# A change to a kernel

A Trainium2 kernel in raw Bass. Each change is traced through the code before it is run; then its result is given, and at the end why.

## The inputs

From the reference program:

~~~python
D_MODEL = 1024
BATCH = 1
SEQ = 512
DEPTH = 1
MEM_LEN = 256
POOL_WINDOWS = (2, 4, 8, 16)
POOL_GROUPS = 4
POOL_GROUP_DIM = D_MODEL // 8
POOL_DIM = POOL_GROUPS * POOL_GROUP_DIM
MLA_HEADS = 8
QK_NOPE_DIM = 128
QK_ROPE_DIM = 64
V_HEAD_DIM = 128
Q_LORA_RANK = 384
KV_LORA_RANK = 256
MLA_V_DIM = MLA_HEADS * V_HEAD_DIM
ROPE_THETA = 10000.0
Q_BLOCK = 128
XATTN_HEADS = 4
XATTN_HEAD_DIM = 128
XATTN_DIM = XATTN_HEADS * XATTN_HEAD_DIM
N_BRANCHES = 3
IN_SPLIT_SIZES = (POOL_DIM, Q_LORA_RANK, KV_LORA_RANK, QK_ROPE_DIM, XATTN_DIM, N_BRANCHES * D_MODEL)
D_IN = sum(IN_SPLIT_SIZES)
N_GROUPS = 4
EXPERTS_PER_GROUP = 8
N_EXPERTS = N_GROUPS * EXPERTS_PER_GROUP
TOP_K = 2
D_EXPERT = D_MODEL // 4
MOE_BLOCK = 128
RMS_EPS = 1e-6
NEG_INF = -1e30
DEPTH_2 = 2
HEAD_DIM = 64
A_Q_HEADS = 8
A_KV_HEADS = 2
WINDOW = 128
B_HEADS = 8
WIN_ROWS = 8
WIN_COLS = 16
QCOLS = 16
KCOLS = QCOLS + WIN_COLS
C_Q_HEADS = 8
C_KV_HEADS = 2
A_Q = A_Q_HEADS * HEAD_DIM
BRANCH_WIDTH = A_Q
def setup_inputs(seed=0):
    out = dict(first_inputs(seed))
    for name, value in second_inputs(seed + 1).items():
        if name != "x":
            out[name + "_2"] = value
    return out
def setup_inputs(seed=0):
    import zlib
    import numpy as np
    out = dict(_drawn_inputs(seed))
    spreads = {}
    factors = {'gate_b': 3.481,
     'q_norm_g': 3.494,
     'mem_norm_g': 3.924,
     'b_router_group': 5.914,
     'b_router_expert': 4.364,
     'ffn1_norm_2': 4.73,
     'mix_norm_2': 8.0,
     'sink_a_2': 8.0,
     'rpb_b_2': 6.037,
     'qnorm_c_2': 8.0,
     'knorm_c_2': 8.0,
     'ffn2_norm_2': 4.974,
     'final_norm_2': 2.728}
    for name, (base, spread) in spreads.items():
        noise = np.random.default_rng([zlib.crc32(name.encode()), seed]).standard_normal(out[name].shape)
        drawn = base * np.exp(spread * noise) if base else spread * noise
        out[name] = __import__('jax').numpy.asarray(drawn.astype(out[name].dtype))
    for name, factor in factors.items():
        out[name] = (out[name] * factor).astype(out[name].dtype)
    return out
~~~

## The kernel

This version passes the check below. Parts that the changes do not touch are left out, as marked.

~~~python
import math
from contextlib import ExitStack, contextmanager
import numpy as np
import concourse.bass as bass
from concourse import mybir
F32 = mybir.dt.float32
F32R = mybir.dt.float32r
I32 = mybir.dt.int32
ALU = mybir.AluOpType
ACT = mybir.ActivationFunctionType
AX = mybir.AxisListType
P = 128
D = 1024
DC = D // P
SEQ = 512
META = 16
L = SEQ + META
# ... lines 18 to 20 left out
N_ACC = 4
EPS = 1e-6
# ... lines 23 to 30 left out
EXPERTS = 32
# ... lines 32 to 65 left out
class Tally:
# ... lines 67 to 76 left out
    def next(self, name, k=1):
        self.n[name] = self.n.get(name, 0) + k
        return self.now(name)
# ... lines 80 to 84 left out
    def acc(self, b=None):
        if b is None:
            b, self.turn = self.turn, (self.turn + 1) % N_ACC
# ... lines 88 to 92 left out
        before = dict(self.n)
# ... lines 94 to 119 left out
LAYER_LOOP = dict(panel=188, acc0=57, acc1=52, acc2=59, acc3=78, gate=24, h=24, hid=44, layer=1, merged=8, normed=24, q=10, raw=16, squares=5,
# ... lines 121 to 129 left out
    def __init__(self, M, scores, lo, hi, turns, values, scale, mode="plain", table=None, head=None,
                 opens=False, closes=False, to=None, sink=None):
        self.M, self.scores, self.lo, self.hi, self.turns, self.values = M, scores, lo, hi, turns, values
        self.scale, self.mode, self.table, self.head = scale, mode, table, head
# ... lines 134 to 151 left out
def build(nc, mem, x, meta, positions, tables, g1, g2, tab, w8, w11, wexp, y, rows_in, rows_out):
# ... lines 153 to 157 left out
    with ctx:
        X = sb("X", [P, DC, L])
# ... lines 160 to 163 left out
        merged = sb("merged", [P, DC, L])
# ... lines 165 to 187 left out
        ps = ctx.enter_context(nc.psum_tensor("ps", [P, 2 * N_ACC, BANK], F32))
# ... lines 189 to 207 left out
        acc_full = [sem(f"acc_full{i}") for i in range(N_ACC)]
        acc_free = [sem(f"acc_free{i}") for i in range(N_ACC)]
        src_ready = sem("src_ready")
        squares = sem("squares")
# ... lines 212 to 393 left out
        def last_squares(c):
            return merged[:, c, :] if c else kb[:, 0, :]
# ... lines 396 to 399 left out
        def _(pe):
# ... lines 401 to 451 left out
            def attention(steps):
                pe.wait_ge(q_ready, T.next("q"))
                def scores(t):
# ... lines 455 to 458 left out
                    for i, (lhs, rhs, col) in enumerate(s.scores):
                        ins = pe.matmul(out[0:s.M, col:col + rhs.shape[-1]], lhs, rhs,
                                        start=col not in seen, stop=last_of[col] == i)
                        seen.add(col)
# ... lines 463 to 720 left out
            for b in range(N_ACC):
# ... lines 722 to 732 left out
            for b in range(N_ACC):
# ... lines 734 to 741 left out
            for c in range(DC):
                pe.wait_ge(squares, 2 * DC + c + 1)
                ins = pe.matmul(ps[:, 2 * b, 0:SEQ], ones, last_squares(c)[:, META:L], start=c == 0, stop=c == DC - 1)
# ... lines 745 to 771 left out
            def mixer():
                ready = normed()
                tiles = token_tiles(True)
                for kind in "abc":
# ... lines 776 to 792 left out
                    else:
                        def head_sums():
                            pe.wait_ge(squares, T.next("squares"))
# ... lines 796 to 800 left out
                        def query_sums(j):
                            pe.wait_ge(squares, T.next("squares"))
# ... lines 803 to 832 left out
            T.next("squares", 3 * DC)
# ... lines 834 to 839 left out
        def _(act):
# ... lines 841 to 845 left out
            def full(b=None):
                b, k = T.acc(b)
                act.wait_ge(acc_full[b], k)
                return b, k
# ... lines 850 to 856 left out
            def norm(n, n_squares=0, src=None, of=D, to_h=False, to=None):
                if n_squares:
                    act.wait_ge(src_ready, T.next("src"))
                    for c in range(n_squares):
                        act.activation(merged[:, c, 0:n], src(c), ACT.Square).then_inc(squares, 1)
# ... lines 862 to 867 left out
            def attention(steps):
                act_of = {}
                def exps(t):
# ... lines 871 to 874 left out
                    top, total = stat[0:s.M, 0, at:at + 1], stat[0:s.M, 1, at:at + 1]
                    out = s_sb[0:s.M, at, s.lo:s.hi + (s.sink is not None)]
                    if s.mode == "plain":
                        act.activation(out, acc_flat(b)[0:s.M, s.lo:s.hi], ACT.Exp, bias=top,
                                       scale=s.scale, accum_out=total).then_inc(acc_free[b], 1)
                    else:
                        act.activation(out, out, ACT.Exp, bias=top,
                                       accum_out=total).then_inc(exp_done, 1)
# ... lines 883 to 896 left out
            def paired_attention(pairs, shape):
                base, turned = T.now("p_max"), T.now("p_turned")
                def exp(t, h):
# ... lines 900 to 903 left out
                    top, total = top_of(t, h)[0:s.M], total_of(t, h)[0:s.M]
                    out = slot_of(shape, t, h)[0:s.M, 0:s.n + (s.sink is not None)]
                    if shape.wide:
                        act.activation(out, scores_of(shape, t, h)[0:s.M, 0:s.n], ACT.Exp, bias=top,
                                       scale=root_of(t, h)[0:s.M], accum_out=total).then_inc(p_exp, 1)
                    else:
                        act.activation(out, out, ACT.Exp, bias=top, scale=-1.0, accum_out=total).then_inc(p_exp, 1)
# ... lines 911 to 962 left out
            norm(SEQ, DC, lambda c: X[:, c, META:L], to_h=True)
# ... lines 964 to 970 left out
            act.wait_ge(src_ready, T.next("src"))
# ... lines 972 to 1007 left out
            act.drain().then_inc(h_rows_ready, 1)
# ... lines 1009 to 1054 left out
            for b in range(N_ACC):
# ... lines 1056 to 1058 left out
            def high_part(d):
                act.wait_ge(normed_chunk, T.next("normed"))
                act.activation(h_hi[:, d, :], t32[:, 2 * (d % 2), :], ACT.Copy).then_inc(normed_hi, 1)
            def sum_root():
                b, k = full()
                act.activation(as_acc(t32[:, 1, :], L), acc(b, L), ACT.Sqrt, scale=1.0 / D).then_inc(acc_free[b], 1)
            def ffn():
                for g in range(GROUPS):
# ... lines 1067 to 1071 left out
                        act.wait_ge(acc_free[b], k + 1)
                        act.activation(s_sb[:, j, 0:L], s_sb[:, j, 0:L], ACT.Silu).then_inc(silu_ready, 1)
                        last_of_panel(then=then)
                    unit(0, first=g == 0)
                    with T.loop(act, UNITS // 2 - 1, **FFN_IN):
                        unit(1)
                        unit(0)
                    unit(1)
                    unit(0, WIDE)
                    if g < GROUPS - 1:
                        with T.loop(act, 3, first=2, **FFN_OUT):
                            several(2, WIDE)
                        several(2)
                    else:
                        for d in range(DC):
                            if d == DC - 2:
                                T.turn = 0
                            last_of_panel(2 + d % 2 if d < DC - 2 else None, WIDE if d < DC - 2 else PANEL)
                            high_part(d)
            def mixer(layer):
                for kind in "abc":
                    if kind != "b":
                        at = COLUMNS["cos_" + kind][0]
                        act.dma_start(flat(cs[:, :, :]), tables[:, at:at + 2 * L]).then_inc(table_in, 16)
                    if kind == "b":
                        with T.loop(act, 2, **PAIRED_LOOP) as g:
                            for c in range(2):
                                for half in range(2):
                                    act.dma_start(aux[:, half, 0:3 * TABLE_COLS],
                                                  tab[bass.ds(layer * 8 + g * 4 + (2 * c + half), 1), :, :]
                                                  .rearrange("h p n -> (h p) n")).then_inc(tab_in[half], 16)
                                several(2)
                                T.next("raw")
                                T.acc()
                                T.acc(0)
                                several(1)
                                paired_attention(blocked_pairs(), BLOCKED_B)
                    else:
                        def head_squares(c):
                            act.wait_ge(raw_q, T.next("raw"))
                            v = t32[:, c % 3, :]
                            if c:
                                act.activation(meta_squares[:, META * (c - 1):META * c], v[:, 0:META], ACT.Square)
                            act.activation(squares_of(c), v, ACT.Square).then_inc(squares, 1)
                        def query_root(j):
                            b, k = full()
                            if j == 3:
                                act.activation(q_root[0:4 * META, 32:34], ps[0:4 * META, 2 * b, 8:10], ACT.Sqrt,
                                               bias=table("eps")[0:4 * META], scale=1.0 / 64)
                            act.activation(q_root[:, 8 * j:8 * j + 8], ps[:, 2 * b, 0:8], ACT.Sqrt,
                                           bias=table("eps"), scale=1.0 / 64).then_inc(acc_free[b], 1)
                        several(1)
                        if kind == "a":
                            sum_root()
                            several(2)
                            T.acc()
                            T.acc()
                            for j in range(1, 4):
                                several(1)
                                T.acc(ACC_O if j == 3 else None)
                            T.next("raw", 6)
                        else:
                            head_squares(0)
                            several(1)
                            head_squares(1)
                            b, k = full()
                            root(b, as_acc(k_root, L), L, 64)
                            T.acc()
                            for j in range(4):
                                several(1)
                                if j < 3:
                                    head_squares(j + 2)
                                query_root(j)
                                T.acc(ACC_O if j == 3 else None)
                            T.next("raw")
                        T.acc(ACC_O)
                        paired_attention(grouped_pairs(kind), GROUPED_A if kind == "a" else GROUPED_C)
                    merge(L, False)
                for d in range(DC):
                    last_of_panel()
# ... lines 1152 to 1161 stand in the diff
            T.next("raw", 2 * MEM_LOOP["raw"] + 1 + MLA_PAIRS * MLA_LOOP["raw"])
            with T.loop(act, LAYERS, **LAYER_LOOP) as layer:
                act.dma_start(p2[:, :], g2[bass.ds(layer, 1), :, :].rearrange("h p n -> (h p) n")).then_inc(layer_in, 16)
                ffn()
                mixer(layer)
                ffn()
            sum_root()
        @block.vector
        def _(ve):
            T = Tally()
            def full(b=None):
                b, k = T.acc(b)
                ve.wait_ge(acc_full[b], k)
                return b, k
            def skip(b=None):
                return T.acc(b)
            def settle():
                ve.drain()
            def rows(ap, n):
                return as_acc(ap, n)
            def two_parts(hi, lo, value, signal):
                ve.tensor_scalar(hi, value, 1.0, None, ALU.mult)
                settle()
                ve.tensor_tensor(lo, value, hi.bitcast(F32), ALU.subtract).then_inc(signal, 1)
            def norm_tail(n, src, gain, chunks, write):
                b, k = skip()
                ve.wait_ge(acc_free[b], k + 1)
                ve.reciprocal(t32[:, 1, 0:n], t32[:, 1, 0:n])
                settle()
                for c in range(chunks):
                    write(c, src(c), p_of(gain, c), t32[:, 1, 0:n])
            def p_of(gain, c):
                tile, at = gain
                return tile[:, at + c:at + c + 1]
            def to_parts(hi, lo, n):
                def write(c, v, g, r):
                    y = t32[:, 2 * (c % 2), 0:n]
                    ve.scalar_tensor_tensor(y, v, g, r, ALU.mult, ALU.mult)
                    settle()
                    two_parts(hi(c), lo(c), y, h_ready)
                return write
            def add_square(n, src):
                settle()
                tmp, total = t32[:, 1:2, 0:n], merged[:, 0:1, 0:n]
                ve.tensor_tensor(tmp, src, src, ALU.mult)
                settle()
                ve.tensor_tensor(total, total, tmp, ALU.add)
            def norm_of_summed(n, src, gain, write, layer=None):
                ve.drain().then_inc(sums_ready, 1)
                if layer is not None:
                    ve.wait_ge(layer_in, layer)
                norm_tail(n, src, gain, DC, write)
            def norm(n, src, gain, write, chunks=DC):
                ve.drain().then_inc(src_ready, 1)
                base = T.now("squares")
                T.next("squares", chunks)
                for c in range(1, chunks):
                    if c > 1:
                        settle()
                    ve.wait_ge(squares, base + (c + 1))
                    ins = ve.tensor_tensor(merged[:, 0, 0:n], merged[:, 0, 0:n], merged[:, c, 0:n], ALU.add)
                ins.then_inc(sums_ready, 1)
                norm_tail(n, src, gain, chunks, write)
            def sum_squares(total, tmp, parts):
                ve.tensor_tensor(total, parts[0], parts[0], ALU.mult)
                for part in parts[1:]:
                    ve.tensor_tensor(tmp, part, part, ALU.mult)
                    settle()
                    ve.tensor_tensor(total, total, tmp, ALU.add)
                    settle()
            def small_tail(b, k, r, src, gain, at, chunks):
                ve.wait_ge(acc_free[b], k + 1)
                ve.reciprocal(r, r)
                settle()
                write = to_parts(lambda c: hid_hi[:, at + c, 0:SEQ], lambda c: hid_lo[:, at + c, 0:SEQ], SEQ)
                for c in range(chunks):
                    write(c, src[:, c, 0:SEQ], p_of(gain, c), r)
            def copy(out, n, b=None):
                b, k = full(b)
                ve.tensor_copy(rows(out, n), acc(b, n)).then_inc(acc_free[b], 1)
# ... lines 1242 to 1244 left out
            def scaled_raw(out, use=None):
                scaled(out, use)
                ve.drain().then_inc(raw_q, 1)
# ... lines 1248 to 1252 left out
            def copy_raw(out, n):
                copy(out, n)
                ve.drain().then_inc(raw_q, 1)
# ... lines 1256 to 1267 left out
            def turn_sum(v, tmp, n, outs, cos=None):
                ve.tensor_tensor(v, v, cs[:, 0, 0:n] if cos is None else cos, ALU.mult)
                settle()
                for r, out in outs:
                    ve.tensor_tensor(out, v[r], tmp[r], ALU.add)
            low, high = slice(0, 64), slice(64, 128)
            def attention(steps, kind, base=0):
                def first(t):
# ... lines 1276 to 1281 left out
                    if s.mode == "plain":
                        ve.tensor_reduce(stat_max, scores[:, s.lo:s.hi], AX.X, ALU.max)
# ... lines 1284 to 1286 left out
                    ve.scalar_tensor_tensor(out[:, s.lo:s.hi], scores[:, s.lo:s.hi], s.scale, s.table,
                                            ALU.mult, ALU.add).then_inc(acc_free[b], 1)
                    settle()
                    ve.tensor_reduce(stat_max, out[:, s.lo:s.hi], AX.X, ALU.max, negate=True).then_inc(max_ready, 1)
                def second(t):
# ... lines 1292 to 1298 left out
                    total = stat[0:s.M, 1, at:at + 1]
                    ve.reciprocal(total, total)
                    settle()
                    out = s_sb[0:s.M, at, s.lo:s.hi]
                    ve.tensor_scalar(out, out, total, None, ALU.mult).then_inc(probs_ready, 1)
# ... lines 1304 to 1321 left out
            def paired_attention(pairs, shape, where, begun=None, later=None):
                scored, turned, exped, kept = T.now("p_scores"), T.now("p_turned"), T.now("p_exp"), T.now("p_spread")
                def first(t, h):
# ... lines 1325 to 1327 left out
                    if shape.wide:
                        ve.tensor_reduce(top, scores, AX.X, ALU.max, negate=True)
# ... lines 1330 to 1340 left out
                    ve.tensor_tensor_reduce(out[:, 0:s.n], scores, s.table(h), -shape.scale, least, ALU.add, ALU.min,
# ... lines 1342 to 1392 left out
            def merge(n, deep, bias, branch, into):
                with T.loop(ve, 2, **(MERGE8 if deep else MERGE4)) as i:
                    def gate(d):
                        b, k = full()
                        if bias:
                            col = G1["gate_b"] + DC * branch
                            ve.tensor_scalar(t32[:, d % 2, 0:n], acc(b, n), p1[:, bass.ds(i * 4 + (col + d), 1)], None,
                                             ALU.add).then_inc(acc_free[b], 1)
# ... lines 1401 to 1404 left out
                    def up(d, g):
# ... lines 1406 to 1414 left out
                        ve.tensor_tensor(merged[at], merged[at], tmp, ALU.add).then_inc(gate_used, 1)
# ... lines 1416 to 1426 left out
            def add_to_x(n, d, factor=1.0, cols=slice(0, L), b=None):
                b, k = full(b)
                x_d = X[:, bass.ds(d, 1), cols]
# ... lines 1430 to 1433 left out
                if factor == 1.0:
                    ve.tensor_tensor(x_d, x_d, src, ALU.add).then_inc(acc_free[b], 1)
                else:
                    ve.scalar_tensor_tensor(x_d, src, factor, x_d, ALU.mult, ALU.add).then_inc(acc_free[b], 1)
            def x_seq(c):
                return X[:, c, META:L]
            def x_all(c):
                return X[:, c, :]
            def route():
# ... lines 1443 to 1450 left out
                D = s_sb[:, 1, 0:per * EXPERTS]
# ... lines 1452 to 1463 left out
                def reduce(out, a, op):
                    ve.tensor_reduce(out, a, AX.X, op)
# ... lines 1466 to 1474 left out
                ve.tensor_tensor(lg, ps[:, 2 * b, 0:per * n].rearrange("p (t n) -> p t n", t=per),
                                 same(p1[:, G1["router_b"]:G1["router_b"] + n], n), ALU.add).then_inc(acc_free[b], 1)
# ... lines 1477 to 1481 left out
                for j in range(N_GROUPS):
# ... lines 1483 to 1485 left out
                    if j:
                        tt(e_sel, e_sel, tmp, ALU.add)
                reduce(m_e, e_sel, ALU.max)
                tt(z[:, :, N_GROUPS:], e_sel, wide4(m_e, PER_GROUP), ALU.subtract)
                ve.drain().then_inc(max_ready, 1)
                ve.wait_ge(exp_done, T.next("exp"))
                reduce(s_g, z[:, :, 0:N_GROUPS], ALU.add)
                reduce(s_e, z[:, :, N_GROUPS:], ALU.add)
# ... lines 1494 to 1500 left out
                ve.scalar_tensor_tensor(e_sel, one_1, -2.0, prob, ALU.mult, ALU.add)
# ... lines 1502 to 1510 left out
                ve.tensor_tensor(t32[:, 2, 0:per * EXPERTS], picks[:, 0:per * EXPERTS], picks[:, per * EXPERTS:], ALU.add)\
                  .then_inc(counts_ready, 1)
                tt(s_12, p_1, p_2, ALU.add)
# ... lines 1514 to 1526 left out
                for more in (2, 3):
                    ve.scalar_tensor_tensor(over, cnt, float(more * P), over, ALU.is_gt, ALU.add)
                    settle()
                ve.tensor_tensor_scan(upto, ones[:, 0:EXPERTS], over, 0.0, ALU.mult, ALU.add)
                settle()
                tt(delta, upto, over, ALU.subtract)
                ve.tensor_scalar(delta, delta, float(P), float((BASE - 1) * P), ALU.mult, ALU.add)
# ... lines 1534 to 1537 left out
                at, r = D.rearrange("p (t e) -> p t e", e=EXPERTS), ranks.rearrange("p (t e) -> p t e", e=EXPERTS)
                ve.scalar_tensor_tensor(at, r, float(P), every(delta), ALU.is_ge, ALU.mult)
                settle()
                tt(at, at, every(route_table("rows_of")), ALU.add)
                ve.tensor_tensor(D, ranks, D, ALU.add).then_inc(acc_free[b], 1)
                settle()
                two = both.rearrange("p (s n) -> p s n", s=2)
                tt(two, picks.rearrange("p (s n) -> p s n", s=2), D.unsqueeze(1).to_broadcast([P, 2, per * EXPERTS]), ALU.mult)
                reduce(rows, both.rearrange("p (s e) -> p s e", e=EXPERTS), ALU.add)
# ... lines 1547 to 1549 left out
                reduce(owner, at_most, ALU.add)
# ... lines 1551 to 1597 left out
            ve.tensor_scalar(turns, turns, big, None, ALU.add)
# ... lines 1599 to 1601 left out
            for part in (c1, c2, c3):
                ve.scalar_tensor_tensor(ang, turns, -part, ang, ALU.mult, ALU.add)
                settle()
            for out, shift in ((0, math.pi / 2), (1, 0.0)):
                ve.tensor_scalar(r, ang, shift, None, ALU.add)
# ... lines 1607 to 1609 left out
                ve.tensor_tensor(r, r, turns, ALU.add)
# ... lines 1611 to 1613 left out
                ve.tensor_tensor(r, r, turns, ALU.add)
# ... lines 1615 to 1617 left out
            ve.drain().then_inc(src_ready, 1)
            with T.loop(ve, 2, **MEM_LOOP) as g:
# ... lines 1620 to 1627 left out
                ve.drain().then_inc(q_ready, 1)
                attention(mem_steps(), "mem", g)
            copy(s_sb[:, 0, 0:SEQ], SEQ)
            ve.drain().then_inc(raw_q, 1)
# ... lines 1632 to 1635 left out
            ve.drain().then_inc(sums_ready, 1)
# ... lines 1637 to 1647 left out
            ve.tensor_tensor(qb[:, 3, 0:SEQ], qb[:, 3, 0:SEQ], t32[:, 2, 0:SEQ], ALU.add).then_inc(sums_ready, 1)
# ... lines 1649 to 1656 left out
            with T.loop(ve, MLA_PAIRS, **MLA_LOOP) as g:
# ... lines 1658 to 1664 left out
                ve.drain().then_inc(q_ready, 1)
# ... lines 1666 to 1672 left out
            for g in range(4):
# ... lines 1674 to 1678 left out
                while lag < w:
                    ve.tensor_tensor(a[:, lag:SEQ], src[:, lag:SEQ], src[:, 0:SEQ - lag], ALU.add)
# ... lines 1681 to 1701 left out
            for d in range(DC):
                add_to_x(SEQ, d, cols=slice(META, L))
                add_square(SEQ, X[:, d:d + 1, META:L])
# ... lines 1705 to 1707 left out
            ve.drain().then_inc(moe_go, 1)
# ... lines 1709 to 1740 left out
            for t in range(4):
# ... lines 1742 to 1745 left out
                ve.scalar_tensor_tensor(first, second, share[:, 4 + t:5 + t], first, ALU.mult, ALU.add).then_inc(summed, 1)
# ... lines 1747 to 1751 left out
            def next_chunk(d, gain):
                settle()
                ve.tensor_scalar(t32[:, 2 * (d % 2), :], X[:, d, :], p_of(gain, d), None, ALU.mult).then_inc(normed_chunk, 1)
# ... lines 1755 to 1757 left out
                add_square(L, X[:, d:d + 1, :])
                if d == DC - 1:
                    ve.drain().then_inc(sums_ready, 1)
                    low_part(d)
                    settle()
            def ffn(gain):
                for g in range(GROUPS):
# ... lines 1765 to 1795 left out
                    else:
                        ve.memset(merged[:, 0, :], EPS * D / P)
# ... lines 1798 to 1802 left out
            def mixer():
# ... lines 1804 to 1808 left out
                for kind in "abc":
                    if kind == "b":
                        with T.loop(ve, 2, **PAIRED_LOOP) as g:
                            for c in range(2):
# ... lines 1813 to 1819 left out
                                ve.drain().then_inc(raw_q, 1)
# ... lines 1821 to 1832 left out
                                ve.drain().then_inc(q_ready, 1)
# ... lines 1834 to 1839 left out
                        continue_with(kind)
                        continue
                    ve.wait_ge(table_in, T.next("table") * 16 + 16)
                    v_raw = aux_flat[:, 0:L]
                    def rotate(c):
                        rotated(t32[:, c % 3, :], s_sb[:, 1, 0:L], L,
                                [(slice(0, P), qb[:, c - 1, :] if c else kb[:, 0, :])],
                                turned_cos if kind == "c" and c == 0 else None)
                        settle()
                    def key_norm(b, k):
                        ve.wait_ge(acc_free[b], k + 1)
                        ve.reciprocal(k_root, k_root)
                        settle()
                        ve.tensor_tensor(kb[:, 0, :], kb[:, 0, :], k_root, ALU.mult)
                    if kind == "a":
                        use = full()
                        invert_root()
                        ve.memset(merged[:, :, :], 0.0)
                        scaled_raw(t32[:, 0, :], use)
                        scaled_raw(t32[:, 1, :])
                        scaled_raw(t32[:, 2, :])
                        rotate(0)
                        rotate(1)
                        for c in range(2, 4):
                            scaled_raw(t32[:, (c + 1) % 3, :])
                            rotate(c)
                        ve.drain().then_inc(q_ready, 1)
                        scaled_raw(v_raw)
                    else:
                        key_gain, query_gain = p2[:, G2["kn"]:G2["kn"] + 1], sinks[:, 10:11]
                        ve.tensor_scalar(rot_k, table("rot32"), key_gain, None, ALU.mult)
                        ve.tensor_scalar(rot_q, table("rot32"), query_gain, None, ALU.mult)
                        ve.tensor_scalar(turned_cos, cs[:, 0, :], key_gain, None, ALU.mult)
                        settle()
                        ve.tensor_scalar(cs[:, 0, :], cs[:, 0, :], query_gain, None, ALU.mult)
                        scaled_raw(t32[:, 0, :])
                        scaled_raw(t32[:, 1, :])
                        sums = skip()
                        rotate(0)
                        key_norm(*sums)
                        for c in range(1, 4):
                            scaled_raw(t32[:, (c + 1) % 3, :])
                            sums = skip()
                            rotate(c)
                        ve.wait_ge(acc_free[sums[0]], sums[1] + 1)
                        ve.reciprocal(q_root[:, 0:24], q_root[:, 0:24])
                        ve.drain().then_inc(q_ready, 1)
                        scaled_raw(v_raw)
                        sums = skip()
                    turned_part(t32[:, 2, :], L, ACC_O)
                    def chunks(to):
                        if to == "meta":
                            return ((slice(None), slice(O4, O4 + 4), slice(0, META)),
                                    weighted[:, 0, 0:4 * META].rearrange("p (a c) -> p a c", c=META))
                        return (slice(None), slice(O4 + to, O4 + to + 1), slice(META, L)), weighted[:, :, 0:BANK]
                    def values():
                        copy_values(ACC_O)
                        ve.drain().then_inc(q_ready, 1)
                    def last_queries():
                        turn_sum(t32[:, 1, :], t32[:, 2, :], L, [(slice(0, P), qb[:, 3, :])])
                        if kind == "c":
                            ve.wait_ge(acc_free[sums[0]], sums[1] + 1)
                            ve.reciprocal(q_root[:, 24:34], q_root[:, 24:34])
                        settle()
                        ve.tensor_copy(qm.rearrange("p (a c) -> p a c", c=META), qb[:, 0:4, 0:META]).then_inc(q_ready, 1)
                    paired_attention(grouped_pairs(kind), GROUPED_A if kind == "a" else GROUPED_C, chunks, values,
                                     last_queries)
                    continue_with(kind)
                settle()
                ve.memset(merged[:, 0, :], EPS * D / P)
                for d in range(DC):
                    add_to_x(L, d)
                    next_chunk(d, (p2, G2["ffn2"]))
            def continue_with(kind):
                merge(L, False, False, 0, kind == "c")
            both, weight = share[:, 0:DC], sinks[:, 0:DC]
            final, first = p1[:, G1["final"]:G1["final"] + DC], p1[:, G1["ffn1"]:G1["ffn1"] + DC]
            settle()
            ve.tensor_tensor(both, final, first, ALU.mult)
            ve.tensor_tensor(weight, final, final, ALU.mult)
# ... lines 1920 to 1935 stand in the diff
                gained[c] = T.next("normed")
                if c:
                    low_part(c - 1)
                ve.wait_ge(squares, T.next("squares"))
                sq = last_squares(c)
                ve.tensor_tensor(total[:, 0:META], total[:, 0:META], sq[:, 0:META], ALU.add)
                ve.scalar_tensor_tensor(total[:, META:L], sq[:, META:L], weight[:, c:c + 1], total[:, META:L], ALU.mult, ALU.add)
                settle()
            ve.drain().then_inc(sums_ready, 1)
            low_part(DC - 1)
            b, k = skip()
            ve.wait_ge(acc_free[b], k + 1)
            ve.reciprocal(last_root, last_root)
            settle()
            for c in range(DC):
                ve.scalar_tensor_tensor(X[:, c, META:L], X[:, c, META:L], final[:, c:c + 1], last_root, ALU.mult, ALU.mult)
            ve.memset(vb_flat[:, P * META_TILE:P * (META_TILE + 1)], 0.0)
            with T.loop(ve, LAYERS, **LAYER_LOOP):
                ve.wait_ge(layer_in, T.next("layer") * 16)
                ffn((p2, G2["mix"]))
                mixer()
                ffn((p2, G2["next"]))
            def write_y(c, v, g, r):
                ve.scalar_tensor_tensor(merged[:, c, 0:SEQ], v[:, META:L], g, r[:, META:L], ALU.mult, ALU.mult)\
                  .then_inc(y_ready, 1)
            norm_tail(L, x_all, (p1, G1["final2"]), DC, write_y)
        @block.gpsimd
        def _(pool):
            T = Tally()
            pool.sem_inc(lo_done, 2)
            def low_part(width):
                m = T.n.get("panel", 0)
                slot = m % 2
                pool.wait_ge(hi_done, T.next("panel"))
                cols = slice(0, width * P)
                pool.tensor_tensor(w_lo[:, slot, cols], raw[:, slot, cols], w_hi[:, slot, cols].bitcast(F32),
                                   ALU.subtract).then_inc(lo_done, 1)
            def several(n, width=PANEL):
                with T.loop(pool, n // 2, panel=2):
                    low_part(width)
                    low_part(width)
            several(PANELS_1)
            pool.wait_ge(zeros_out, 16)
            pool.wait_ge(h_rows_ready, 1)
            pool.wait_ge(rows_ready, 1)
            for t in range(4):
                for slot in range(2):
                    at = to_row[:, 4 * slot + t:4 * slot + t + 1]
                    pool.indirect_dma_start(rows_in, bass.IndirectOffsetOnAxis(at, 0), h_rows[t], None)\
                        .then_inc(rows_sent, 16)
            def e_low_part(n, p):
                pool.wait_ge(*hi_part(n, p))
                pool.tensor_tensor(e_w_lo[p], e_raw[p], e_w_hi[p].bitcast(F32), ALU.subtract)\
                    .then_inc(e_lo_down_pool, 1)
            for n in range(BLOCKS):
                e_low_part(n, 4)
            pool.wait_ge(y_row_out[0], 16 * ((BLOCKS + 1) // 2))
            pool.wait_ge(y_row_out[1], 16 * (BLOCKS // 2))
            for t in range(4):
                for slot in range(2):
                    at = to_row[:, 4 * slot + t:4 * slot + t + 1]
                    pool.indirect_dma_start(picked[slot][t], None, rows_out, bass.IndirectOffsetOnAxis(at, 0))\
                        .then_inc(picked_in[t], 16)
            with T.loop(pool, LAYERS, **LAYER_LOOP):
                for stage in range(3):
                    if stage == 1:
                        several(MIX_PANELS)
                    else:
                        with T.loop(pool, GROUPS, **GROUP_LOOP):
                            several(2 * UNITS)
                            several(DC, WIDE)
            low_part(PANEL)
            low_part(PANEL)
        @block.sync
        def _(sp):
            T = Tally()
            sp.dma_start(X[:, :, META:L], x).then_inc(const_in, 16)
            sp.dma_start(X[:, :, 0:META], meta).then_inc(const_in, 16)
            sp.dma_start(flat(qb[:, :, :])[:, 0:DC * MEM], mem).then_inc(const_in, 16)
            sp.dma_start(cs[:, 0, 0:SEQ].bitcast(I32), positions.to_broadcast([P, SEQ])).then_inc(const_in, 16)
# ... lines 2016 to 2095 left out
def constant_tables():
# ... lines 2097 to 2113 left out
    put("eps", np.full((P, 1), EPS))
# ... lines 2115 to 2120 left out
    after = np.where(p[None, :] <= p[:, None], 0, NEG)
    put("causal", np.concatenate([np.zeros((P, SEQ - P)), after], axis=1))
    before = np.where(p[None, :] >= p[:, None], 0, NEG)
# ... lines 2124 to 2138 left out
def weight_stream(a):
# ... lines 2140 to 2167 left out
    merge(w_in, gates + 2 * D, a["w_br_mem"][0], False)
# ... lines 2169 to 2178 left out
    merge(w_in, gates + D, a["w_br_mla"][0], True)
# ... lines 2180 to 2193 left out
    for l in range(LAYERS):
# ... lines 2195 to 2203 left out
        for n, kind in enumerate("abc"):
# ... lines 2205 to 2215 left out
            merge(w_in, gates + D * n, br[n] if kind == "b" else rows_of_pairs(br[n]), False)
# ... lines 2217 to 2222 left out
def expert_panels(a):
    out = []
    for e in range(EXPERTS):
# ... lines 2226 to 2228 left out
        for f in range(2):
            out.append(block_of(a["w_down_e"][0][e], f, 0, D))
# ... lines 2231 to 2238 left out
    which = []
# ... lines 2240 to 2248 left out
    which = np.concatenate(which, axis=1)
# ... lines 2250 to 2269 left out
def kernel(**inputs):
# ... lines 2271 to 2277 left out
    rows_in = nc.dram_tensor("rows_in", (ROWS, D), F32).ap()
    rows_out = nc.dram_tensor("rows_out", (ROWS, D), F32).ap()
# ... lines 2280 to 2282 left out
    return np.ascontiguousarray(y.transpose(1, 0, 2).reshape(D, SEQ).T[None])
~~~

## The check

Each version is built for the chip and then run in the instruction-level simulator with its race detector on. The run must end, and the outputs must be finite and agree with the reference within bounds. A version can fail by a data race, a semaphore race, a deadlock, NaN or inf, wrong values, a read of memory that it has not written, or a refusal by the build. The simulator fills memory that was never written with NaN and refuses most reads of bytes that still belong to an earlier tile.

## Change 1, to the kernel above

~~~diff
--- before.py
+++ after.py
@@ -1152,10 +1152,12 @@
                     high_part(d)
             act.dma_start(masks[:, :], tables[:, COLUMNS["band"][0]:COLUMNS["band"][0] + COLUMNS["band"][1]])\
                .then_inc(table_in, 16)
-            for c in range(DC):
-                if c % 2 == 0:
-                    act.wait_ge(src_ready, T.next("src"))
-                act.activation(last_squares(c), X[:, c, :], ACT.Square).then_inc(squares, 1)
+            for b in range(N_ACC):
+                act.wait_ge(src_ready, T.next("src"))
+                for c in (2 * b, 2 * b + 1):
+                    act.activation(last_squares(c), X[:, c, :], ACT.Square).then_inc(squares, 1)
+                high_part(b)
+            for c in range(N_ACC, DC):
                 high_part(c)
             b, k = full()
             root(b, last_root, SEQ, D)
@@ -1920,16 +1922,14 @@
             settle()
             ve.tensor_scalar(weight, weight, EPS, None, ALU.add)
             total = merged[:, 0, :]
+            for b in range(N_ACC):
+                full(b)
+                x_two = X[:, 2 * b:2 * b + 2, META:L]
+                ve.tensor_tensor(x_two, x_two, ps[:, 2 * b:2 * b + 2, :], ALU.add).then_inc(acc_free[b], 1)
+                ve.drain().then_inc(src_ready, 1)
+            ve.memset(total[:, 0:META], EPS * D / P)
+            ve.memset(total[:, META:L], EPS * EPS * D / P)
             for c in range(DC):
-                if c % 2 == 0:
-                    b = c // 2
-                    full(b)
-                    if c == 0:
-                        ve.memset(total[:, 0:META], EPS * D / P)
-                        ve.memset(total[:, META:L], EPS * EPS * D / P)
-                    x_two = X[:, c:c + 2, META:L]
-                    ve.tensor_tensor(x_two, x_two, ps[:, c:c + 2, :], ALU.add).then_inc(acc_free[b], 1)
-                    ve.drain().then_inc(src_ready, 1)
                 h = t32[:, 2 * (c % 2), :]
                 ve.tensor_scalar(h[:, 0:META], X[:, c, 0:META], first[:, c:c + 1], None, ALU.mult)
                 ve.tensor_scalar(h[:, META:L], X[:, c, META:L], both[:, c:c + 1], None, ALU.mult).then_inc(normed_chunk, 1)
~~~

### Trace

1. The hunks in order.
   - Scalar hunk: the last-squares loop becomes four trips over `b`. Each waits on `src_ready`, issues two Squares into `last_squares(c)` with `squares` increments, then `high_part(b)`. `high_part(4..7)` follow. Touched: `X`, `kb[:, 0, :]`, `merged[:, 1..7]`, `h_hi`, `t32` slots 0 and 2, and the semaphores `src_ready`, `squares`, `normed_chunk`, `normed_hi`.
   - Vector hunk: the four PSUM adds into `X` move ahead of the chunk loop. Each still has its `acc_free[b]` increment and its `drain().then_inc(src_ready, 1)`. The two memsets of `total = merged[:, 0, :]` move after all four drains. The `c % 2 == 0` block leaves the chunk loop, and its drain goes with it.

2. Counts on `src_ready`. The old Scalar code waited at c = 0, 2, 4, 6 and Vector incremented at the same four points. Now there are four waits, one per b, and four increments, one per b. `T.next("src")` advances by four before and after the change, so the waits keep their values.

3. Counts on `squares`. Scalar still issues eight Squares in the order c = 0..7: b=0 gives 0, 1; b=1 gives 2, 3; b=3 gives 6, 7. The tensor engine waits `squares >= 2 * DC + c + 1`, that is 17 for c=0 and 24 for c=7. Its matmul reads `last_squares(c)`: `kb` for c=0 and `merged[:, c, :]` otherwise. Order and final value are unchanged. It never reads `merged[:, 0, :]`, so the moved memset does not meet that reader.

4. Can the new `high_part` order hang? Scalar after b=0 waits for the first new `normed_chunk` increment. Vector gives it at c=0, after the adds for b=0..3, which wait only on `acc_full[0..3]`. At c=0 Vector then waits for the first square, which Scalar issued before `high_part(0)`.
   - c=1: Vector gives `normed_chunk` 2, runs `low_part(0)`, which needs `high_part(0)`, then waits for square 2, already issued.
   - c=2: `normed_chunk` 3, `low_part(1)` needs `high_part(1)`. That one sits after squares 3 and 4 on Scalar, whose `src_ready` was sent long before. Square 3 is there too.
   - c=3: `low_part(2)` needs `high_part(2)`, after squares 5 and 6; available.
   - c=7: `low_part(6)` needs `high_part(6)`, after all squares; its chunk was given at c=6.
   In general `high_part(k)` for k below 4 needs chunk k, and chunk k needs squares up to k and, through `low_part(k - 2)`, `high_part(k - 2)`, all issued before it. There is no cycle between these two engines. The tensor engine's lines that fill the four accumulators are left out. Each add still waits its own `acc_full[b]`, and nothing printed makes any of these four fills depend on a square.

5. `t32` slot reuse. Chunk c writes slot `2 * (c % 2)`. Chunk 2 overwrites slot 0, last read by `high_part(0)` and `low_part(0)`. `low_part(0)` runs at c=1 before the write; its body is left out, but its place relative to chunk 2 did not change. The same distance holds for chunk 7 over chunk 5.

6. The adds. `x_two` is `X[:, 2b:2b+2, META:L]`, 2 x 512 columns, against `ps[:, 2b:2b+2, :]`. This is one SBUF and one PSUM input into an SBUF output, as before. The four adds touch disjoint chunks of `X` and disjoint bank pairs. Explicit `full(b)` does not advance `T.turn`, so the later `skip()` still picks the same accumulator as the Scalar `full()`. Each Square of `X[:, c, :]` follows a `src_ready` increment attached to a drain behind its add: b=0 covers c=0, 1 and b=3 covers c=6, 7. Vector's chunk read of `X[:, 0, ...]` follows the fourth drain. These reads are covered.

7. The memsets of `total`. Is `weight` or anything earlier in `merged[:, 0, :]` still in use? `weight` is finished by the drains in the adds. The old code also memset `total` after `full(0)`; the new place is only later, and Scalar writes `merged` from chunk 1 up. Writes against earlier readers are no new concern.

8. Now the readers after the memsets. The old order at c=0 was: both memsets, the add, `ve.drain().then_inc(src_ready, 1)`, two `tensor_scalar`, then the wait on `squares`, then `ve.tensor_tensor(total[:, 0:META], total[:, 0:META], sq[:, 0:META], ALU.add)`. The drain stood between write and read. The new order is:
   - fourth `ve.drain().then_inc(src_ready, 1)`
   - `ve.memset(total[:, 0:META], EPS * D / P)`
   - `ve.memset(total[:, META:L], EPS * EPS * D / P)`
   - c=0: `tensor_scalar` into `h[:, 0:META]`, then into `h[:, META:L]` with the `normed_chunk` increment
   - `if c:` is false, so `low_part` with any wait of its own is skipped
   - `ve.wait_ge(squares, T.next("squares"))`
   - the read and write of `total[:, 0:META]`, then `scalar_tensor_tensor` on `total[:, META:L]`.
   No drain is left between.

9. Does the `squares` wait close it? The increment it meets is Scalar's Square of c=0, which follows the first `src_ready`, sent before the second, third and fourth adds and before both memsets. The wait therefore says nothing about the memsets. Scalar's `normed_chunk` wait in `high_part(0)` comes after Squares 0 and 1, so it is not carried back by this increment either. The memsets carry no semaphore increment of their own.

10. Does Vector's queue order close it? The Trainium skill's Vector engine page says the automatic pipeline flush does not make a same-engine read-after-write safe, with stale reads measured when no semaphore stands between. It also says one intervening Vector op removed the staleness it measured, and here two `tensor_scalar` stand between. That is an observation on silicon, not a completion relation a race detector can use. The kernel itself puts `settle()`, a drain, between dependent operations even with another one between: `sum_squares` writes `total`, then `tmp`, then settles before reading both. So the write at the memset and the read at c=0 are unordered: 16 columns in one pair and 512 in the other.

11. Later trips. For c=1 onward the printed `settle()` at the end of each trip orders the `total` updates, and the final `drain().then_inc(sums_ready, 1)` covers the tensor engine. Only c=0 is exposed.

12. Weighing. Semaphore counts, slot reuse, accumulator turns and the two-engine cycle all close. What remains is the missing drain between the moved memsets and the first accumulation into `merged[:, 0, :]`, present on every schedule because the sequence is fixed. Values might well come out right, since two operations intervene, but the race detector is on. The forecast is a data race on `total` between the Vector memset and the first `tensor_tensor`. The residual doubt is whether the detector counts intervening operations as enough.

Verdict before the run: it fails with a data race (chance of passing: 12 in 100).

### Result

The version failed with a data race.

~~~text
RaceCondition: Single-core race (core 0)
READ(merged) without proper synchronization with prior op WRITE(merged) which is DVE instruction #1002, but this READ is only synchronized with DVE instructions through #1001.
Prior Instruction I-18526 : DVE Memset out=[dt.float32@merged_set:[[4224, 128], [1, 16]]] mode=Const constant=923154365 
Current Instruction I-18531 : DVE TensorTensor wait:S[squares]>=17 out=[dt.float32@merged_set:[[4224, 128], [1, 16]]] in=[dt.float32@merged_set:[[4224, 128], [1, 16]], dt.float32@kb_set:[[1056, 128], [1, 16]]] op=AluOpType.add 
~~~

## Trying a fix

Steps 8 to 10 found it: I-18526 is the moved META memset, DVE #1002; I-18531 is c = 0's first add, synchronized only through #1001, and `S[squares]>=17` does not cover it. The META:L pair has the same gap. One drain behind both memsets covers both.

~~~diff
--- before.py
+++ after.py
@@ -1930,4 +1930,5 @@
             ve.memset(total[:, 0:META], EPS * D / P)
             ve.memset(total[:, META:L], EPS * EPS * D / P)
+            settle()
             for c in range(DC):
                 h = t32[:, 2 * (c % 2), :]
~~~

The drain stands after both memsets and before every read of `total`, so both column ranges are ordered. It increments no semaphore and waits only on Vector's own earlier work, so counts, slots and the handshake with Scalar stay as traced. The adds into `X` are already drained. The remaining doubt is a second fault in left-out lines, such as the tensor engine's accumulator waits or `low_part`; their relative order is unchanged, so a pass is likely. Chance of passing: 93 in 100.

The patched version passed the check.

The pass confirms that the missing drain was the fault: `settle()` cures it and keeps the regrouped adds, though the patched version was not run on a chip. A drain just before the first accumulation would also serve. The forecast's "their relative order is unchanged" holds only for the added drain. Against the kernel before change 1 it is false: `low_part(0)` once ran before the adds of b = 1 to 3 and now follows them.

## Why change 1 failed

The check's message shows the rule for Vector: a read there needs synchronization with its producer on the same engine, and the kernel's `settle()` calls follow it. Before the change, the drain behind the c=0 add stood between the memsets and the first accumulation.

For the chip, the Trainium skill's Vector engine page reports stale reads between consecutive operations, and that one intervening operation removed them. Three intervene here, so likely only the checker objects. No chip run shows it.

The trace in hindsight. The forecast was right, by the real cause. Steps 8 and 9 decided it.

Step 12 says "two operations intervene". The true count is three for each pair. The second memset and two `tensor_scalar` lie before the first read. Two `tensor_scalar` and the `tensor_tensor` lie before `scalar_tensor_tensor` reads the other columns.

The residual doubt of step 12 is settled: the detector does not count intervening operations as synchronization. Steps 4 and 5 rested in part on left-out lines, the body of Vector's `low_part` and the tensor engine's filling of the accumulators. The patched version keeps the change's loop order there, and it passed.

To carry over. When a write is moved past a drain on the Vector engine, look, before its first reader on that same engine, for a drain behind the write or for a wait on an increment that is given only after the write is complete. A wait met by an increment released before the write does not order it, and this checker does not accept intervening operations instead.
